# A change to a kernel

A Trainium2 kernel in raw Bass. Each change is traced through the code before it is run; then its result is given, and at the end why.

## The inputs

From the reference program:

~~~python
D_MODEL = 1024
BATCH = 1
SEQ = 256
DEPTH = 1
N_HEADS_ATTN = 8
HEAD_DIM = 64
ATTN_WIDTH = N_HEADS_ATTN * HEAD_DIM
IDX_HEADS = 8
IDX_DIM = 32
TOPK_MAX = 256
Q_BLOCK = 128
CONV_WIDTH = D_MODEL - ATTN_WIDTH
CONV_GROUPS = 8
CONV_K = 3
MIX_WIDTH = ATTN_WIDTH + CONV_WIDTH
ROPE_THETA = 500000.0
ROPE_DIM = HEAD_DIM // 4
D_FF = ((-(-8 * D_MODEL // 3)) + 255) // 256 * 256
DEEPNORM_ALPHA = (2.0 * DEPTH) ** 0.25
DEEPNORM_BETA = (8.0 * DEPTH) ** -0.25
EPS = 1e-5
NEG_INF = -1e30
IN_SPLITS = (ATTN_WIDTH, HEAD_DIM, HEAD_DIM, IDX_HEADS * IDX_DIM, IDX_DIM, IDX_HEADS,
             CONV_WIDTH, CONV_WIDTH, CONV_WIDTH)
IN_COLS = sum(IN_SPLITS)
DEPTH_2 = 2
N_MIXERS = 4
N_PER_MIXER = tuple((DEPTH_2 - m + N_MIXERS - 1) // N_MIXERS for m in range(N_MIXERS))
PLE_DIM = 256
ROPE_THETA_2 = 10000.0
EPS_2 = 1e-6
D_FF_2 = (-((-8 * D_MODEL) // 3) + 255) // 256 * 256
GLA_HEADS = 4
GLA_DK = D_MODEL // 2
GLA_DV = D_MODEL
GLA_HK = GLA_DK // GLA_HEADS
def setup_inputs(seed=0):
    out = dict(first_inputs(seed))
    for name, value in second_inputs(seed + 1).items():
        if name != "x":
            out[name + "_2"] = value
    return out
def setup_inputs(seed=0):
    import zlib
    import numpy as np
    out = dict(_drawn_inputs(seed))
    spreads = {}
    factors = {'ple_norm_2': 5.684,
     'gla_b_gate_f_2': 8.0,
     'gla_b_gate_b_2': 8.0,
     'diff_g_q_2': 3.644,
     'diff_g_k_2': 3.703,
     'diff_lam_q1_2': 2.864,
     'diff_lam_k1_2': 5.567,
     'diff_lam_k2_2': 6.176,
     'diff_g_sub_2': 2.796}
    for name, (base, spread) in spreads.items():
        noise = np.random.default_rng([zlib.crc32(name.encode()), seed]).standard_normal(out[name].shape)
        drawn = base * np.exp(spread * noise) if base else spread * noise
        out[name] = jnp.asarray(drawn.astype(out[name].dtype))
    for name, factor in factors.items():
        out[name] = (out[name] * factor).astype(out[name].dtype)
    return out
~~~

## The kernel

This version passes the check below. Parts that the changes do not touch are left out, as marked.

~~~python
from contextlib import ExitStack
import numpy as np
import concourse.bass as bass
from concourse import mybir
F32 = mybir.dt.float32
F32R = mybir.dt.float32r
ALU = mybir.AluOpType
ACT = mybir.ActivationFunctionType
AX = mybir.AxisListType.X
P = 128
T = 256
D = 1024
KT = D // P
# ... lines 14 to 18 left out
IH, ID = 8, 32
# ... lines 20 to 24 left out
RANK, TAU = 16, 16.0
# ... lines 26 to 28 left out
SLAB = 4096
# ... lines 30 to 40 left out
    at, n = {}, 0
    for name, k in rows:
        at[name] = n
# ... lines 44 to 78 left out
class Phase:
    def __init__(self, name, n, cols, tiles, dmas, by="split", loop=False, ahead=True, ring=True,
                 slot=None):
        self.name, self.n, self.cols, self.tiles, self.dmas = name, n, cols, tiles, dmas
        self.by, self.split, self.loop, self.ahead, self.ring = by, by == "split", loop, ahead, ring
        self.slot = slot
def plan():
# ... lines 86 to 88 left out
    direct = lambda name, slot: Phase(name, 1, SLAB, 4, 1, by="direct", ahead=False, slot=slot)
    phases = [
        ada(0), ada(1), ada(2), ada(3),
# ... lines 92 to 98 stand in the diff
        Phase("out2", 2, SLAB, 4, 1), *ffn(2), *ple(2),
    ]
# ... lines 101 to 103 left out
    slot_dmas, last = [0, 0], [None, None]
    for ph in phases:
        ph.s0, ph.j0, ph.tile0, ph.used0 = len(slabs), used["split"] // 4, tile, used[ph.by]
        if ph.slot is None:
            ph.slot = 1 - slot
        ph.landed, ph.free = [], []
# ... lines 110 to 121 left out
    for n, ph in enumerate(phases):
        ph.next = next((q for q in phases[n + 1:] if q.split), None) if ph.ahead else None
    return phases
PHASES = plan()
PH = {ph.name: ph for ph in PHASES}
class At:
    def __init__(self, i, it=None, b=None):
        self.i, self.it, self.b = i, it, b
        self.parity = i % 2 if it is None else (1 + b) % 2
    def of(self, values):
        if self.it is None:
            return values[self.i]
        step = values[3 + self.b] - values[1 + self.b]
        return self.it * step + values[1 + self.b]
    def lin(self, base, per):
        return base + self.i * per if self.it is None else self.it * (2 * per) + (base + (1 + self.b) * per)
# ... lines 138 to 149 left out
def wait(eng, sem, value):
    if not isinstance(value, int) or value > 0:
        eng.wait_ge(sem, value)
class Steps:
    def __init__(self, eng, own):
        self.eng, self.own, self.n = eng, own, {}
    def seen(self, sem, k=1):
        self.n[sem.name] = self.n.get(sem.name, 0) + k
    def next(self, sem, k=1):
        self.seen(sem, k)
        self.eng.wait_ge(sem, self.n[sem.name])
# ... lines 161 to 163 left out
    def did(self, ins, sem=None):
        sem = sem or self.own
        self.seen(sem)
        ins.then_inc(sem, 1)
    def link(self, ins, sem=None):
        self.did(ins, sem)
        self.again(sem)
class Banks:
    def __init__(self, pe):
        self.pe, self.n, self.last = pe, {}, {}
    def settle(self, b):
        if b.name in self.last:
            self.pe.wait_ge(*self.last[b.name])
    def claim(self, b, sem):
        self.settle(b)
        self.n[sem.name] = self.n.get(sem.name, 0) + 1
        self.last[b.name] = (sem, self.n[sem.name])
        return self.n[sem.name]
    def skip(self, b, sem, total):
        self.n[sem.name] = max(self.n.get(sem.name, 0), total)
        self.last[b.name] = (sem, total)
def build(nc, a, out):
    ctx = ExitStack()
    with ctx:
# ... lines 188 to 203 left out
        ones = sb("ones", P)
# ... lines 205 to 218 left out
        res = sb("res", KT * T)
        om = sb("om", KT * T)
        ohi, olo = sb("ohi", KT * T, F32R), sb("olo", KT * T, F32R)
        p_hi, p_lo = sb("p_hi", 2 * 2 * T, F32R), sb("p_lo", 2 * 2 * T, F32R)
        mean = sb("mean", T)
        sq_sum = sb("sq_sum", T)
        rstd = sb("rstd", T + 2)
        work = sb("work", 2048)
        acthi, actlo = sb("acthi", FT * T, F32R), sb("actlo", FT * T, F32R)
        U = place["acthi"]
# ... lines 229 to 231 left out
        macc0 = [sb(f"macc{i}", 512, at=place["om"] + 512 * i) for i in range(4)]
        acc_a, acc_b, acc_c = sb("acc_a", 512, at=place["mean"]), sb("acc_b", 512, at=place["wgate"]), sb("acc_c", 512, at=U + 10248)
        rows_a, rows_b, rows_c = (sb(f"rows_{n}", P, at=U + 1024 + P * i) for i, n in enumerate("abc"))
        early = [sb(f"early{i}", SLAB, at=U + 1408 + SLAB * i) for i in range(2)]
# ... lines 236 to 246 left out
        W = place["work"]
# ... lines 248 to 250 left out
        dsq = sb("dsq", 2 * T, at=W)
        gsq = sb("gsq", 2 * T, at=W + 1024)
        om_next = sb("om_next", 2 * T, at=W + 512)
        xhi, dhi = sb("xhi", KT * T, F32R, at=U + 2048), sb("dhi", KT * T, F32R, at=U + 6144)
        xlo = sb("xlo", KT * T, F32R, at=place["om"])
        gt, sg = sb("gt", 2 * T, at=W), sb("sg", 2 * T, at=W + 512)
        ut, prod = sb("ut", 2 * T, at=W + 1024), sb("prod", 2 * T, at=W + 1536)
# ... lines 258 to 277 left out
        G = [ctx.enter_context(nc.psum_tensor(f"gemm{i}", [P, 512], F32)) for i in range(4)]
        X = [ctx.enter_context(nc.psum_tensor(f"aux{i}", [P, 512], F32)) for i in range(4)]
# ... lines 280 to 284 left out
        sq_added = sem("sq_added")
# ... lines 286 to 293 left out
        tile_done = sem("tile_done")
        dve_read = sem("dve_read")
# ... lines 296 to 298 left out
        om_ready, ohi_ready, olo_ready = sem("om_ready"), sem("ohi_ready"), sem("olo_ready")
        sq_ready, stat_done, sd_ready = sem("sq_ready"), sem("stat_done"), sem("sd_ready")
        squares_summed = sem("squares_summed")
        mean_done, mean_ready, mean_squared, centered, normed, res_ready = (
            sem("mean_done"), sem("mean_ready"), sem("mean_squared"), sem("centered"), sem("normed"), sem("res_ready"))
# ... lines 304 to 314 left out
        gate_in, up_in, silu_done, prod_done, acthi_ready, actlo_ready = (
            sem("gate_in"), sem("up_in"), sem("silu_done"), sem("prod_done"), sem("acthi_ready"), sem("actlo_ready"))
        pp_ready, ple_in, ple_sig, ple_prod = sem("pp_ready"), sem("ple_in"), sem("ple_sig"), sem("ple_prod")
        ple_added = sem("ple_added")
# ... lines 319 to 336 left out
        def B(name, t=0, n=1):
            return cols_b[:, COL_B[name] + t:COL_B[name] + t + n]
        def tl(buf, t, n=1, w=T):
            if isinstance(t, int):
                return buf[:, t * w:(t + n) * w]
            return buf[:, bass.ds(t * w, n * w)]
        def bc(ap, n):
            w = ap.shape[1]
            return ap.rearrange("p (r n) -> p r n", r=1).to_broadcast([P, n, w])
        def v3(ap, n):
            return ap.rearrange("p (r n) -> p r n", r=n)
# ... lines 348 to 363 left out
        def gate_up(wg, cg, wu, cu):
# ... lines 365 to 368 left out
        def down(w):
# ... lines 370 to 405 left out
        def bank_of(ph, at, t):
            if ph.tiles == 2:
                return G[2 * at.parity + t], 512
# ... lines 409 to 425 stand in the diff
        def _(sp):
            sp.dma_start(rows_c[0:KT, :], a["c"][0].rearrange("(r n) -> r n", n=P)).then_inc(c_in, 16)
# ... lines 428 to 433 left out
            def load_x():
                sp.dma_start(v3(xin[:, :], 2), a["x"][0].rearrange("(t p) n -> p t n", p=P)).then_inc(x_in, 16)
# ... lines 436 to 446 left out
            for ph in PHASES:
# ... lines 448 to 452 left out
                def load(at, ph=ph):
                    slot = (ph.slot + at.parity) % 2
                    if ph.free[0 if at.it is not None else at.i] is not None:
                        by = {f[0] for f in (ph.free[1:] if at.it is not None else [ph.free[at.i]])}
                        assert len(by) == 1
                        done = reader_done[by.pop()]
# ... lines 459 to 477 left out
        def _(pool):
# ... lines 479 to 526 left out
            def add_square(m, a0, slots, parity, n=None):
                wait(pool, sq_added, m + a0)
                src = tl(slots, parity)
                if isinstance(m, int) and m == 0:
                    pool.tensor_copy(sq_sum[:, :], src).then_inc(sq_added, 1)
                else:
                    last = isinstance(m, int) and m == KT - 1
                    pool.tensor_tensor(sq_sum[:, :], sq_sum[:, :], src, ALU.add).then_inc(
                        squares_summed if last else sq_added, 1)
            def sum_squares_early(name):
                n, a0, ph = me.n.get(sq_ready.name, 0), me.n.get(sq_added.name, 0), PH[name]
                def body(at):
                    for t in range(ph.tiles):
                        m = at.lin(t, ph.tiles)
                        pool.wait_ge(sq_ready, m + (n + 1))
                        add_square(m, a0, dsq, t % 2 if ph.tiles > 1 else at.parity)
                rounds(pool, ph, body)
                me.seen(sq_ready, KT)
                me.seen(sq_added, KT - 1)
# ... lines 546 to 562 stand in the diff
            def layer_sums(name):
                n = me.n.get(ln_sq_ready.name, 0)
                for t in range(1, KT - 1):
                    pool.wait_ge(dve_read, FIRST_RES[name] + t + 1)
# ... lines 567 to 574 left out
            pool.wait_ge(tile_done, PH["down0"].tile0)
# ... lines 576 to 610 left out
        def _(act):
# ... lines 612 to 629 left out
            def split(ph, at, q):
# ... lines 631 to 634 left out
                act.activation(whi[hslot][:, q * w:(q + 1) * w], raw[slot][:, q * w:(q + 1) * w],
                               ACT.Copy).then_inc(hi_ready, 1)
            def ahead(ph, at, q):
                nxt = follow(ph, at)
                if nxt is None:
                    return
                if q == 0:
                    wait(act, tile_done, at.lin(ph.tile0, ph.tiles))
                split(*nxt, q)
            def high_and_square(m, o, a0, src, hi, slots, parity):
                wait(act, om_ready, m + (o + 1))
# ... lines 646 to 653 stand in the diff
                if free:
                    wait(act, tile_done, free)
# ... lines 656 to 673 left out
            def squares(groups, src, buf):
# ... lines 675 to 685 left out
            for t in range(KT):
                me.did(act.activation(tl(om, t), tl(res, t), ACT.Identity, bias=mod[:, t:t + 1],
                                      scale=mod[:, 8 + t:9 + t]), om_ready)
            def tile_square(freed):
                def after(at, t, tiles):
                    m = at.lin(t, tiles)
                    wait(act, dve_read, m + (freed + 1))
                    act.activation(tl(ln_sq, m), tl(res, m), ACT.Square, scale=D ** -0.5).then_inc(ln_sq_ready, 1)
                return after
            def evac(dst_of, sem_, scale_of=None):
                def one(ph, at, t):
                    wait(act, tile_done, at.lin(ph.tile0 + t + 1, ph.tiles))
                    bank, n = bank_of(ph, at, t)
                    kw = {"scale": scale_of(t)} if scale_of else {}
                    me.did(act.activation(dst_of(at, t), bank[:, 0:n], ACT.Copy, **kw), sem_)
                return one
            def gemm(name, one=None, after=None):
# ... lines 703 to 709 stand in the diff
                        if after:
                            after(at, t)
                rounds(act, ph, body)
            def split_all(name, free=None, qs=range(4)):
                if free:
                    wait(act, tile_done, PH[free].tile0 + 4)
                for q in qs:
                    split(PH[name], At(0), q)
            def take(name, t, dst, ready):
                wait(act, tile_done, PH[name].tile0 + t + 1)
# ... lines 720 to 735 left out
            me.did(act.activation(v3(vtok[:, :], 2)[:, :, HD:72], tok[:, :, HD:72], ACT.Copy,
                                  scale=IH ** -0.5 * ID ** -0.5), v_src)
# ... lines 738 to 807 left out
            high_parts(6, 7, 2, 3)
# ... lines 809 to 828 stand in the diff
                        me.did(act.activation(tl(res, t), tl(res, t), ACT.Identity, bias=b[:, t:t + 1],
                                              scale=g[:, t:t + 1]), res_ready)
# ... lines 831 to 833 left out
            def ffn(k):
                n0 = FT * k
                def high(n, t, j):
                    wait(act, prod_done, n + 1)
                    act.activation(tl(acthi, t), tl(prod, j), ACT.Copy).then_inc(acthi_ready, 1)
                def after(at, t):
                    if t % 2 == 0:
                        return
                    j = t // 2
                    n, m = at.lin(n0 + j, 2), at.lin(j, 2)
                    wait(act, gate_in, n + 1)
                    wait(act, prod_done, n - 1)
                    act.activation(tl(sg, j), tl(gt, j), ACT.Silu).then_inc(silu_done, 1)
                    if not (isinstance(m, int) and m == 0):
                        high(n - 1, m - 1, 1 - j)
                gemm(f"gate_up{k}", after=after)
                high(n0 + FT - 1, FT - 1, 1)
                log_exp()
# ... lines 852 to 867 stand in the diff
            for d in range(2):
# ... lines 869 to 894 left out
            for h in range(GH + 1):
# ... lines 896 to 898 left out
                if h == 0:
                    wait(act, tile_done, PH["gla_r"].tile0 + 8)
                else:
                    act.wait_ge(go_read, h)
# ... lines 903 to 930 stand in the diff
                    buf = d_q if base == 0 else d_k
                    if t % 2 == 1:
                        r = base + 2 * at.i + t // 2
                        act.wait_ge(qk_src, 2 * r + 2)
                        if r >= 2:
                            act.wait_ge(qk_stat, r - 1)
                        me.did(act.activation(tl(d_sq, r % 2, w=512), tl(buf, 2 * (r - base), 2), ACT.Square), qk_sq)
                    if t == 3:
                        r = base + 2 * at.i
                        if r >= 2:
                            act.wait_ge(qk_normed, r)
                        roots([(X[n], tl(d_rs, n, w=512)) for n in range(2)], 1.0 / HD, 1, qk_stat, qk_sd)
                gemm(name, after=after)
            gemm("diff_v", evac(v_dst(d_v), v_ready, v_scale))
            for i in range(NH + 1):
# ... lines 946 to 959 left out
                if i >= 1:
# ... lines 961 to 963 left out
                    me.did(act.activation(tl(d_pt, (i - 1) % 2, w=512), X[(i - 1) % 2][:, :], ACT.Copy), pt_ready)
# ... lines 965 to 971 stand in the diff
            for n in range(4):
                w = 256 if n < 3 else P
                act.wait_ge(out_done, min(2 * n + 2, KT - 1))
                act.activation(v3(o_tok[:, :], 2)[:, :, 256 * n:256 * n + w], v3(X[(n + 1) % 4][:, :], 2)[:, :, 0:w],
                               ACT.Copy).then_inc(out_read, 1)
        @block.vector
        def _(dve):
            me = Steps(dve, dve_step)
            def low(ph, at, q):
                slot, w = (ph.slot + at.parity) % 2, ph.cols // 4
                hslot = (ph.j0 + at.parity) % 2
                dve.wait_ge(hi_ready, at.lin(4 * ph.j0 + q + 1, 4))
                dve.tensor_tensor(wlo[hslot][:, q * w:(q + 1) * w], raw[slot][:, q * w:(q + 1) * w],
                                  whi[hslot][:, q * w:(q + 1) * w].bitcast(F32), ALU.subtract).then_inc(lo_ready, 1)
            def gemm(name, one=None, after=None, unroll=False):
                ph = PH[name]
                def body(at):
# ... lines 989 to 995 stand in the diff
                            one(at, t, bank_of(ph, at, t)[0])
                        if after:
                            after(at, t)
                if unroll:
                    for i in range(ph.n):
# ... lines 1001 to 1006 stand in the diff
                if free:
                    wait(dve, tile_done, free)
                def rest(t):
                    me.next(ohi_ready)
                    me.did(low_part(t, tl(om, t), hi, lo), olo_ready)
                last = None
                for t in order:
# ... lines 1014 to 1016 left out
                    last = t
# ... lines 1018 to 1140 left out
            def mix_norm(*tiles):
                for t in tiles:
                    if t % 2 == 0:
                        me.next(sd_ready)
                    gain = A("attn_norm_g", t) if t < 4 else A("conv_norm_g", t - 4)
# ... lines 1146 to 1194 left out
            me.link(dve.tensor_tensor(lam[:, 4:5], lam[:, 3:4], lam[:, 2:3], ALU.subtract))
            me.link(dve.tensor_scalar(lam[:, 4:5], lam[:, 4:5], -LAMBDA_INIT, None, ALU.add))
# ... lines 1197 to 1205 stand in the diff
                        g = mod[:, gate + m:gate + m + 1] if isinstance(m, int) else mod[:, bass.ds(m + gate, 1)]
# ... lines 1207 to 1214 stand in the diff
                me.link(dve.tensor_tensor(mod[:, 24:40], X[3][:, 24:40], A("b_ada", 24, 16), ALU.add), mod_read)
                me.link(dve.tensor_scalar(mod[:, 32:40], mod[:, 32:40], 1.0, None, ALU.add))
# ... lines 1217 to 1227 left out
            def layer_norm(n):
                me.again(dve_read)
                me.next(mean_done)
                me.link(dve.tensor_scalar(mean[:, :], X[0][:, 0:T], 1.0 / D, None, ALU.mult), mean_ready)
# ... lines 1232 to 1280 stand in the diff
                n0 = FT * k
                def one(at, t, bank):
                    j = t // 2
                    n = at.lin(n0 + j, 2)
                    wait(dve, silu_done if t % 2 == 0 else prod_done, n - 1)
# ... lines 1286 to 1290 left out
                    ins.then_inc(gate_in if t % 2 == 0 else up_in, 1)
                def part_beside(at, t):
                    if t == 3 and 1 <= at.i <= 2 * PARTS:
                        modulate_part(6 * PARTS + at.i - 1)
                gemm(f"gate_up{k}", one, None if k else part_beside, unroll=k == 0)
# ... lines 1296 to 1302 stand in the diff
                    c = COL_B["ple_norm_2"] + KT * (k - 1)
                    gain = cols_b[:, c + m:c + m + 1] if isinstance(m, int) else cols_b[:, bass.ds(m + c, 1)]
                    dve.wait_ge(dve_read, at.lin(d + 1, 1))
                    dve.tensor_scalar(tl(om, m), tl(res, m), gain, None, ALU.mult).then_inc(om_ready, 1)
                    dve.wait_ge(ohi_ready, at.lin(h + 1, 1))
                    dve.tensor_tensor(tl(olo, m), tl(om, m), tl(ohi, m).bitcast(F32), ALU.subtract).then_inc(olo_ready, 1)
                def inputs(at, t):
                    if at.it is not None or at.i:
                        return
                    for layer in range(2):
                        me.next(p_trans)
# ... lines 1314 to 1353 stand in the diff
            for q in range(4):
                low(PH["gla_k"], At(0), q)
# ... lines 1356 to 1360 left out
            def scaled(buf, ready, k=None):
# ... lines 1362 to 1371 left out
                wait(dve, tile_done, PH["gla_q"].tile0 + t + 1)
# ... lines 1373 to 1436 left out
            def make(t):
# ... lines 1438 to 1441 left out
                return dve.scalar_tensor_tensor(tl(om, t), tl(g_r, t), B("gla_g_out_2", t % 2), tl(g_rs, t // 2),
                                                ALU.mult, ALU.mult)
# ... lines 1444 to 1452 stand in the diff
            def normalize(r):
                me.next(qk_sd)
# ... lines 1455 to 1465 left out
            for base, name in ((0, "diff_q"), (4, "diff_k")):
                def after(at, t, base=base):
                    r = base + 2 * at.i
                    if t == 1 and r:
                        turn(r - 2)
                    if t == 3:
                        if r:
                            turn(r - 1)
                        normalize(r)
                        normalize(r + 1)
# ... lines 1476 to 1502 left out
                    me.next(pv_done)
                    me.did(dve.tensor_copy(tl(d_o, i - 3), X[2 + (i - 3) % 2][:, 0:T]), mixed_ready)
# ... lines 1505 to 1510 stand in the diff
            dve.wait_ge(out_done, KT)
            dve.tensor_copy(v3(o_tok[:, :], 2)[:, :, D - P:D], v3(G[0][:, :], 2)[:, :, 0:P]).then_inc(last_read, 1)
        @block.tensor
        def _(pe):
            banks = Banks(pe)
            me = Steps(pe, None)
            def three(dst, st_hi, st_lo, mv_hi, mv_lo, start, stop_):
                pe.matmul(dst, st_hi, mv_hi, start=start, stop=False)
                pe.matmul(dst, st_hi, mv_lo, start=False, stop=False)
                return pe.matmul(dst, st_lo, mv_hi, start=False, stop=stop_)
            def slab_view(ph, buf, shape):
                if shape == "gate_up":
                    return buf[:, :].rearrange("p (k g n) -> p k g n", k=KT, g=2)
# ... lines 1524 to 1530 stand in the diff
                    if before:
                        before(at)
                    hslot = (ph.j0 + at.parity) % 2
# ... lines 1534 to 1539 stand in the diff
                            by = gate_in if t % 2 == 0 else up_in
                            if first:
                                banks.claim(bank, by)
                            else:
                                wait(pe, by, at.lin(FT * int(name[-1]) + t // 2 - 1, 2))
                        elif shape == "down" and not first:
                            wait(pe, freed, at.lin(base - 1, 1))
# ... lines 1547 to 1596 left out
            def keep_warm(bank, n, moving=None):
                moving = const[:, 0:512] if moving is None else moving
                banks.settle(bank)
                for _ in range(n):
                    pe.matmul(bank[:, 0:moving.shape[1]], ones[:, :], moving, start=True, stop=True)
# ... lines 1602 to 1756 left out
            def next_operand():
# ... lines 1758 to 1771 stand in the diff
            STREAM = [banks.n[dve_read.name]]
            def out_columns(i, ts, ks, first, last):
                ph = PH["out0"]
                hi, lo = (slab_view(ph, b[(ph.j0 + i) % 2], "plain") for b in (whi, wlo))
                for t in ts:
                    if first:
                        banks.claim(G[t], dve_read)
                    for n, k in enumerate(ks):
                        if t == 0 and i == 0:
                            pe.wait_ge(olo_ready, OUT_ORDER.index(k) + 1)
# ... lines 1782 to 1795 left out
            def ffn(k, stat):
                def after(at, t):
                    if stat and t == 0 and at.it is None and at.i == 0:
                        stats()
# ... lines 1800 to 1823 left out
            def ple(k):
                start = next_operand()
                gemm(f"ple_proj{k}", pp_ready, shape="ple")
# ... lines 1827 to 1836 stand in the diff
            pe.wait_ge(landed[slot], ph.landed[0])
            banks.claim(X[1], z_ready)
            for k in range(KT):
                pe.wait_ge(olo_ready, start + k + 1)
# ... lines 1841 to 1861 left out
            def outputs(h):
# ... lines 1863 to 1865 left out
                first = True
                for e in range(2):
                    for tt in range(TT):
# ... lines 1869 to 1872 left out
                        first = False
# ... lines 1874 to 1935 left out
            start = next_operand()
# ... lines 1937 to 1943 stand in the diff
                    if t == 3:
                        if r:
                            partners(r - 1)
                        block_sums(r)
                        block_sums(r + 1)
# ... lines 1949 to 2016 left out
~~~

## The check

Each version is built for the chip and then run in the instruction-level simulator with its race detector on. The run must end, and the outputs must be finite and agree with the reference within bounds. A version can fail by a data race, a semaphore race, a deadlock, NaN or inf, wrong values, a read of memory that it has not written, or a refusal by the build. The simulator fills memory that was never written with NaN and refuses most reads of bytes that still belong to an earlier tile.

## Change 1, to the kernel above

~~~diff
--- before.py
+++ after.py
@@ -92,7 +92,7 @@
         Phase("in_kv", 1, 8 * KV, 0, 1, by="kv", ahead=False, slot=0),
         direct("in_q", 1), direct("in_gc", 0), direct("in_hc", 1), direct("in_gb", 0),
         Phase("out0", 2, SLAB, 4, 1, slot=1), *ffn(0),
-        Phase("gla_z", 1, 8 * 3 * RANK, 0, 2, by="pe"), Phase("gla_q", 1, SLAB, 4, 1),
+        Phase("gla_q", 1, SLAB, 4, 1), Phase("gla_z", 1, 8 * 3 * RANK, 0, 2, by="pe"),
         Phase("gla_k", 1, SLAB, 4, 1), Phase("gla_v", 2, SLAB, 2, 1), Phase("gla_r", 2, SLAB, 4, 1),
         Phase("out1", 2, SLAB, 4, 1), *ffn(1), *ple(1),
         Phase("diff_q", 2, SLAB, 4, 1), Phase("diff_k", 2, SLAB, 4, 1), Phase("diff_v", 2, SLAB, 2, 1),
@@ -409,17 +409,30 @@
             if ph.tiles == 8:
                 return (G + X[1:])[t % 7], T
             return G[at.parity if ph.tiles == 1 else t], T
-        def quarters(ph, t):
-            early = {1: (4,), 2: (2, 2), 4: (2, 2, 0, 0), 8: (4,) + 7 * (0,)}
-            each = early[ph.tiles]
-            return range(sum(each[:t]), sum(each[:t + 1]))
+        WIDE = ("gate_up0", "out1", "out2")
+        EVICT_FIRST = ("out1", "out2", "ple_gate1", "ple_gate2")
+        DONE_BEFORE = {"gate_up0": 4, "gate_up1": 2, "gate_up2": 2, "diff_q": 2}
+        def quarters(ph, at, t, act=False):
+            first = isinstance(at.i, int) and at.i == 0
+            if first and ph.name in WIDE:
+                each = (4, 0, 0, 0)
+            elif ph.name in EVICT_FIRST:
+                each = (2, 0, 0, 0) if act else (1, 0, 0, 0)
+            else:
+                each = {1: (4,), 2: (2, 2), 4: (2, 2, 0, 0), 8: (4,) + 7 * (0,)}[ph.tiles]
+            done = DONE_BEFORE.get(ph.name, 0) if first else 0
+            return range(max(done, sum(each[:t])), sum(each[:t + 1]))
+        def quarter_between(ph, at, t, act=False):
+            if ph.name not in EVICT_FIRST or (at.i == 0 and ph.name in WIDE):
+                return ()
+            return {0: (2,), 1: (3,)}.get(t, ()) if act else {0: (1,), 1: (2,), 2: (3,)}.get(t, ())
         def follow(ph, at):
             if at.it is not None:
                 return ph, At(at.i + 1, at.it, at.b + 1)
             if at.i + 1 < ph.n:
                 return ph, At(at.i + 1)
             return (ph.next, At(0)) if ph.next else None
-        FIRST_RES = {"out0": 5, "down0": 5 + KT}
+        FIRST_RES = {"out0": 5, "down0": 5 + KT, "out1": 5 + 2 * KT + 8, "out2": 5 + 4 * KT + 8}
         reader_done = {"split": lo_ready, "mod": mod_done, "kv": kv_done, "direct": tile_done, "pe": z_done}
         block = ctx.enter_context(nc.Block())
         @block.sync
@@ -546,17 +559,22 @@
                 me.seen(squares_summed)
             def ple(k):
                 a0 = me.n.get(sq_added.name, 0)
-                for t in range(KT if k == 1 else KT - 1):
+                def square(m):
+                    me.next(sq_ready)
+                    add_square(m, a0, gsq, m % 2)
+                for t in range(KT - 1):
                     me.next(ple_sig)
                     if t == 0:
                         me.next(pp_ready, KT)
                     if t >= 2:
                         pool.wait_ge(ple_added, KT * (k - 1) + t - 1)
                     me.did(pool.tensor_tensor(tl(prod, t % 2), tl(sg, t % 2), tl(pp, t), ALU.mult), ple_prod)
-                    if k == 1:
-                        for m in {KT - 1: (t - 2, t - 1, t)}.get(t, (t - 2,) if t >= 2 else ()):
-                            me.next(sq_ready)
-                            add_square(m, a0, gsq, m % 2)
+                    if k == 1 and t:
+                        square(t - 1)
+                me.seen(ple_sig)
+                if k == 1:
+                    square(KT - 2)
+                    square(KT - 1)
                 if k == 1:
                     me.seen(sq_added, KT - 1)
                     me.seen(squares_summed)
@@ -646,8 +664,12 @@
                 act.activation(tl(hi, m), src, ACT.Copy).then_inc(ohi_ready, 1)
                 wait(act, sq_added, m + (a0 - 1))
                 act.activation(tl(slots, parity), tl(res, m), ACT.Square).then_inc(sq_ready, 1)
-            def next_seen():
-                for sem_ in (om_ready, ohi_ready, sq_ready):
+            def scaled_high_and_square(m, gain, a0, hi, slots):
+                act.activation(tl(hi, m), tl(res, m), ACT.Copy, scale=gain).then_inc(ohi_ready, 1)
+                wait(act, sq_added, m + (a0 - 1))
+                act.activation(tl(slots, m % 2), tl(res, m), ACT.Square).then_inc(sq_ready, 1)
+            def next_seen(scaled=False):
+                for sem_ in (ohi_ready, sq_ready) if scaled else (om_ready, ohi_ready, sq_ready):
                     me.seen(sem_, KT)
                 me.seen(sq_added, KT - 1)
             def prep(order=range(KT), free=None, squares=False, then=None, hi=ohi):
@@ -703,7 +725,7 @@
                 ph = PH[name]
                 def body(at):
                     for t in range(ph.tiles):
-                        for q in quarters(ph, t):
+                        for q in quarters(ph, at, t, act=True):
                             ahead(ph, at, q)
                         if one:
                             one(ph, at, t)
@@ -809,20 +831,29 @@
             square0 = tile_square(FIRST_RES["out0"])
             gemm("out0", after=lambda at, t: square0(at, t, 4))
             def layer_norm(n, squares):
-                me.next(mean_ready)
-                me.did(act.activation(sq_sum[:, :], mean[:, :], ACT.Square), mean_squared)
+                if n == 0:
+                    ahead(PH["gate_up0"], At(0), 0)
+                me.next(mean_done)
+                me.did(act.activation(sq_sum[:, :], X[0][:, 0:T], ACT.Square, scale=1.0 / D), mean_squared)
+                me.seen(mean_done)
                 me.next(var_ready)
                 me.link(act.activation(rstd[:, 0:T], rstd[:, 0:T], ACT.Ln))
                 me.did(act.activation(rstd[:, 0:T], rstd[:, 0:T], ACT.Exp, scale=-0.5), sd_ready)
                 wait(act, tile_done, PH["out0" if n == 0 else "down0"].tile0 + 8)
                 g, b = (fold[:, 0:8], fold[:, 8:16]) if n == 0 else (fold[:, 32:40], fold[:, 40:48])
                 for t in range(KT):
-                    if t % 2 == 0:
+                    if t in (0, 1, 2, 4, 6):
                         me.next(normed)
                     me.did(act.activation(tl(ohi, t), tl(res, t), ACT.Identity, bias=b[:, t:t + 1], scale=g[:, t:t + 1]),
                            ohi_ready)
                     me.did(act.activation(tl(om, t), tl(res, t), ACT.Identity, bias=b[:, t:t + 1], scale=g[:, t:t + 1]),
                            om_ready)
+                if n == 0:
+                    for q in range(1, 4):
+                        ahead(PH["gate_up0"], At(0), q)
+                    return
+                scale_residual(1, squares)
+            def scale_residual(n, squares):
                 g, b = (fold[:, 16:24], fold[:, 24:32]) if n == 0 else (A("ln2_g", 0, 8), A("ln2_b", 0, 8))
                 for t in range(KT + 1):
                     if t < KT:
@@ -852,16 +883,29 @@
                 o, a0 = me.n.get(om_ready.name, 0), me.n.get(sq_added.name, 0)
                 early = lambda at, t: high_and_square(at.i, o, a0, tl(om, at.i), ohi, dsq, at.parity)
                 square0 = tile_square(FIRST_RES["down0"])
-                gemm(f"down{k}", after=early if k else lambda at, t: square0(at, t, 1))
+                def scaled_then_square(at, t):
+                    if at.it is None and at.i == 0:
+                        scale_residual(0, False)
+                    square0(at, t, 1)
+                gemm(f"down{k}", after=early if k else scaled_then_square)
                 if k:
                     next_seen()
             layer_norm(0, False)
             ffn(0)
             layer_norm(1, True)
-            def out_gemm(name):
-                o, a0 = me.n.get(om_ready.name, 0), me.n.get(sq_added.name, 0)
-                gemm(name, after=lambda at, t: high_and_square(4 * at.i + t, o, a0, tl(om_next, t % 2), ohi, dsq, t % 2))
-                next_seen()
+            def out_gemm(name, row):
+                a0, ph = me.n.get(sq_added.name, 0), PH[name]
+                def after(at, t):
+                    m = 4 * at.i + t
+                    act.wait_ge(dve_read, FIRST_RES[name] + m + 1)
+                    scaled_high_and_square(m, B("norm_ffn_2", row + m), a0, ohi, dsq)
+                    for q in quarter_between(ph, at, t, act=True):
+                        ahead(ph, at, q)
+                gemm(name, after=after)
+                next_seen(scaled=True)
+            def next_quarters(name):
+                for q in range(DONE_BEFORE[name]):
+                    ahead(PH[name], At(0), q)
             gemm("gla_q")
             root(X[0], T + 2, 1.0 / D, 1, rstd[:, :])
             gemm("gla_k")
@@ -903,28 +947,31 @@
                     me.did(act.activation(tl(g_sq, 2 * h - 2, 2), tl(g_o, 2 * h - 2, 2), ACT.Square), sq_ready)
             roots([(G[n], g_rs[:, 512 * n:512 * n + 512]) for n in range(2)], 1.0 / GDV, 1)
             prep(hi=xhi, free=PH["gla_r"].tile0 + 8)
-            out_gemm("out1")
+            out_gemm("out1", 0)
             def ple(k):
                 gemm(f"ple_proj{k}", evac(lambda at, t: tl(pp, t), pp_ready))
                 root(X[0], T, 1.0 / D, 1, rstd[:, 0:T])
                 def after(at, t):
-                    n = KT * (k - 1) + 4 * at.i + t
+                    m = 4 * at.i + t
+                    n = KT * (k - 1) + m
                     act.wait_ge(ple_in, n + 1)
-                    wait(act, ple_prod, n - 1)
+                    wait(act, ple_prod, n - k)
                     act.activation(tl(sg, t % 2), tl(gt, t % 2), ACT.Sigmoid).then_inc(ple_sig, 1)
-                    m = 4 * at.i + t
-                    if early and m:
-                        high_and_square(m - 1, o, a0, tl(om, m - 1), dhi, gsq, (m - 1) % 2)
-                o, a0 = me.n.get(om_ready.name, 0), me.n.get(sq_added.name, 0)
-                early = k == 1
+                    for q in quarter_between(ph, at, t, act=True):
+                        ahead(ph, at, q)
+                    if k == 1:
+                        act.wait_ge(ple_added, m + 1)
+                        scaled_high_and_square(m, B("norm_mix_2", KT + m), a0, dhi, gsq)
+                a0, ph = me.n.get(sq_added.name, 0), PH[f"ple_gate{k}"]
                 gemm(f"ple_gate{k}", after=after)
-                if early:
-                    high_and_square(KT - 1, o, a0, tl(om, KT - 1), dhi, gsq, 1)
-                    next_seen()
+                if k == 1:
+                    next_seen(scaled=True)
+            next_quarters("gate_up1")
             root(X[0], T, 1.0 / D, 1, rstd[:, 0:T])
             ffn(1)
             ple(1)
             log_exp()
+            next_quarters("diff_q")
             root(X[0], T + 2, 1.0 / D, 1, rstd[:, :])
             for base, name in ((0, "diff_q"), (4, "diff_k")):
                 def after(at, t, base=base):
@@ -965,7 +1012,8 @@
             squares((2, 3), d_o, d_nsq)
             roots([(G[g], tl(d_nsq, 2 * g, 2)) for g in range(4)], 1.0 / (2 * HD), 1)
             prep(hi=xhi, free=PH["diff_v"].tile0 + 4)
-            out_gemm("out2")
+            out_gemm("out2", KT)
+            next_quarters("gate_up2")
             root(X[0], T, 1.0 / D, 1, rstd[:, 0:T])
             ffn(2)
             ple(2)
@@ -989,7 +1037,7 @@
                     for t in range(ph.tiles):
                         nxt = follow(ph, at)
                         if nxt is not None:
-                            for q in quarters(ph, t):
+                            for q in quarters(ph, at, t):
                                 low(*nxt, q)
                         if one:
                             wait(dve, tile_done, at.lin(ph.tile0 + t + 1, ph.tiles))
@@ -1001,6 +1049,16 @@
                         body(At(i))
                 else:
                     rounds(dve, ph, body)
+            def low_between(ph, at, t):
+                nxt = follow(ph, at)
+                if nxt is not None:
+                    for q in quarter_between(ph, at, t):
+                        low(*nxt, q)
+            def next_lows(name):
+                for q in range(DONE_BEFORE[name]):
+                    low(*follow(PH[name], At(0)), q)
+            def scaled_low(m, gain, hi, lo):
+                return dve.scalar_tensor_tensor(tl(lo, m), tl(res, m), gain, tl(hi, m).bitcast(F32), ALU.mult, ALU.subtract)
             def low_part(m, src, hi, lo):
                 return dve.tensor_tensor(tl(lo, m), src, tl(hi, m).bitcast(F32), ALU.subtract)
             def prep(make, order=range(KT), free=None, hi=ohi, lo=olo):
@@ -1197,9 +1255,11 @@
             me.did(dve.tensor_scalar(lam[:, 5:6], B("diff_g_sub_2"), 1.0 - LAMBDA_INIT, None, ALU.mult))
             dve.wait_ge(res_scaled, 1)
             me.seen(pv_done, NH)
-            def residual(tiles, gate=None):
+            def residual(tiles, gate=None, scaled=0):
                 def one(at, t, bank):
                     m = at.lin(t, tiles)
+                    if scaled and isinstance(m, int) and m == 0:
+                        dve.wait_ge(res_ready, scaled)
                     if gate is None:
                         ins = dve.tensor_tensor(tl(res, m), bank[:, 0:T], tl(res, m), ALU.add)
                     else:
@@ -1207,8 +1267,8 @@
                         ins = dve.scalar_tensor_tensor(tl(res, m), bank[:, 0:T], g, tl(res, m), ALU.mult, ALU.add)
                     ins.then_inc(dve_read, 1)
                 return one
-            def add_to_residual(name, gate=None, after=None):
-                gemm(name, residual(PH[name].tiles, gate), after)
+            def add_to_residual(name, gate=None, after=None, scaled=0):
+                gemm(name, residual(PH[name].tiles, gate, scaled), after)
                 me.seen(dve_read, PH[name].tiles * PH[name].n)
             def second_fold():
                 dve.wait_ge(mod_done, 10)
@@ -1232,49 +1292,55 @@
                 def center(t):
                     me.did(dve.tensor_tensor(v3(tl(res, t, 2), 2), v3(tl(res, t, 2), 2), bc(mean[:, :], 2),
                                              ALU.subtract), centered)
-                def scale(t):
-                    me.did(dve.tensor_tensor(v3(tl(res, t, 2), 2), v3(tl(res, t, 2), 2), bc(rstd[:, 0:T], 2),
+                def scale(t, k):
+                    me.did(dve.tensor_tensor(v3(tl(res, t, k), k), v3(tl(res, t, k), k), bc(rstd[:, 0:T], k),
                                              ALU.mult), normed)
                 def rest(t):
                     me.next(om_ready)
                     me.next(ohi_ready)
                     me.did(low_part(t, tl(om, t), ohi, olo), olo_ready)
-                center(0)
+                me.next(mean_done)
                 me.next(mean_squared)
                 me.link(dve.tensor_tensor(rstd[:, 0:T], X[1][:, 0:T], sq_sum[:, :], ALU.subtract))
                 me.link(dve.tensor_scalar(rstd[:, 0:T], rstd[:, 0:T], 0.0, EPS1, ALU.max, ALU.add), var_ready)
+                center(0)
                 center(2)
                 me.next(sd_ready)
                 me.again(centered)
                 wait(dve, tile_done, PH["out0" if n == 0 else "down0"].tile0 + 8)
-                scale(0)
-                scale(2)
+                scale(0, 1)
+                scale(1, 1)
+                scale(2, 2)
+                rest(0)
                 center(4)
-                rest(0)
+                rest(1)
                 me.again(centered)
-                scale(4)
-                rest(1)
+                scale(4, 2)
+                rest(2)
                 center(6)
-                rest(2)
+                rest(3)
                 me.again(centered)
-                scale(6)
-                for t in range(3, KT):
+                scale(6, 2)
+                rest(4)
+                if n == 0:
+                    low(PH["gate_up0"], At(1), 0)
+                for t in range(5, KT):
                     rest(t)
+                if n == 0:
+                    for q in range(1, 4):
+                        low(PH["gate_up0"], At(1), q)
             def root():
                 me.next(sd_ready)
             def out_gemm(name, row):
-                d, l = me.n.get(dve_read.name, 0), me.n.get(olo_ready.name, 0)
+                assert me.n[dve_read.name] == FIRST_RES[name]
                 def rest(m):
                     me.next(ohi_ready)
-                    me.did(low_part(m, tl(om_next, m % 2), ohi, olo), olo_ready)
+                    me.did(scaled_low(m, B("norm_ffn_2", row + m), ohi, olo), olo_ready)
                 def after(at, t):
                     m = 4 * at.i + t
-                    dve.wait_ge(dve_read, d + m + 1)
-                    wait(dve, olo_ready, l + m - 1)
-                    me.did(dve.tensor_scalar(tl(om_next, m % 2), tl(res, m), B("norm_ffn_2", row + m), None, ALU.mult),
-                           om_ready)
                     if m:
                         rest(m - 1)
+                    low_between(PH[name], at, t)
                 add_to_residual(name, None, after)
                 rest(KT - 1)
             def ffn(k):
@@ -1296,7 +1362,6 @@
                 if k == 0:
                     dve.wait_ge(mod_done, 12)
                     me.link(dve.tensor_tensor(mod[:, 40:48], X[3][:, 40:48], A("b_ada", 40, 8), ALU.add), mod_read)
-                    dve.wait_ge(res_ready, KT)
                 d, h = me.n.get(dve_read.name, 0), me.n.get(ohi_ready.name, 0)
                 def early(at, t):
                     m = at.i
@@ -1314,40 +1379,35 @@
                         me.link(dve.tensor_copy(tl(p_hi, layer, w=512), X[2 + layer][:, :]))
                         me.did(dve.tensor_tensor(tl(p_lo, layer, w=512), X[2 + layer][:, :],
                                                  tl(p_hi, layer, w=512).bitcast(F32), ALU.subtract), p_read)
-                add_to_residual(f"down{k}", 40 if k == 0 else None, early if k else inputs)
+                add_to_residual(f"down{k}", 40 if k == 0 else None, early if k else inputs, 0 if k else KT)
                 if k:
                     for sem_ in (om_ready, ohi_ready, olo_ready):
                         me.seen(sem_, KT)
             def ple(k):
                 gemm(f"ple_proj{k}")
                 root()
+                ph = PH[f"ple_gate{k}"]
                 def rest(t):
                     me.next(ohi_ready)
-                    me.did(low_part(t, tl(om, t), dhi, xlo), olo_ready)
+                    me.did(scaled_low(t, B("norm_mix_2", KT + t), dhi, xlo), olo_ready)
                 def add(t):
-                    if k == 2 and t == KT - 1:
-                        dve.wait_ge(ple_sig, 2 * KT)
+                    if t == KT - 1:
+                        dve.wait_ge(ple_sig, k * KT)
                         me.link(dve.tensor_tensor(tl(prod, t % 2), tl(sg, t % 2), tl(pp, t), ALU.mult))
                     else:
                         me.next(ple_prod)
-                    ins = dve.tensor_tensor(tl(res, t), tl(res, t), tl(prod, t % 2), ALU.add)
-                    if k == 2:
-                        me.did(ins, ple_added)
-                        return
-                    me.link(ins, ple_added)
-                    me.did(dve.tensor_scalar(tl(om, t), tl(res, t), B("norm_mix_2", KT + t), None, ALU.mult), om_ready)
-                    if t:
-                        rest(t - 1)
-                    if t == KT - 1:
-                        rest(t)
+                    me.did(dve.tensor_tensor(tl(res, t), tl(res, t), tl(prod, t % 2), ALU.add), ple_added)
                 def one(at, t, bank):
                     m = 4 * at.i + t
                     wait(dve, ple_sig, KT * (k - 1) + m - 1)
                     me.did(dve.tensor_tensor(tl(gt, t % 2), bank[:, 0:T], rstd[:, 0:T], ALU.mult), ple_in)
-                    if m:
-                        add(m - 1)
+                    if k == 1 and m:
+                        rest(m - 1)
+                    low_between(ph, at, t)
+                    add(m)
                 gemm(f"ple_gate{k}", one)
-                add(KT - 1)
+                if k == 1:
+                    rest(KT - 1)
             layer_norm(0)
             ffn(0)
             layer_norm(1)
@@ -1444,9 +1504,11 @@
             prep(make, free=PH["gla_r"].tile0 + 8, hi=xhi, lo=xlo)
             dve.wait_ge(res_ready, 2 * KT)
             out_gemm("out1", 0)
+            next_lows("gate_up1")
             root()
             ffn(1)
             ple(1)
+            next_lows("diff_q")
             root()
             def pair(r):
                 return tl(d_q, 2 * r, 2) if r < 4 else tl(d_k, 2 * r - 8, 2)
@@ -1505,6 +1567,7 @@
             me.again(mixed_ready)
             prep(group_make(d_o, d_nsq, lambda t: lam[:, 5:6]), free=PH["diff_v"].tile0 + 4, hi=xhi, lo=xlo)
             out_gemm("out2", KT)
+            next_lows("gate_up2")
             root()
             ffn(2)
             ple(2)
@@ -1524,7 +1587,7 @@
                 k = {"down": FT, "ple": 2}.get(shape, KT)
                 return buf[:, 0:ph.cols].rearrange("p (k n) -> p k n", k=k)
             def gemm(name, freed, shape="plain", olo_from=None, order=range(KT), after=None, before=None,
-                     operand=(ohi, olo)):
+                     operand=(ohi, olo), wide=6):
                 ph = PH[name]
                 base = banks.n.get(freed.name, 0) if freed is not None else 0
                 def body(at):
@@ -1534,6 +1597,27 @@
                     hi, lo = (slab_view(ph, b[hslot], shape) for b in (whi, wlo))
                     pe.wait_ge(lo_ready, at.lin(4 * (ph.j0 + 1), 4))
                     first = isinstance(at.i, int) and at.i == 0
+                    def slab_tile(v, t, k):
+                        if shape == "gate_up":
+                            return v[:, k, t % 2, (t // 2) * P:(t // 2 + 1) * P]
+                        return v[:, k, t * P:(t + 1) * P]
+                    if first and ph.name in WIDE:
+                        for n_, k in enumerate(order):
+                            for t in range(ph.tiles) if n_ < wide else (0,):
+                                if t == 0:
+                                    pe.wait_ge(olo_ready, olo_from + n_ + 1)
+                                if n_ == 0:
+                                    banks.claim(G[t], (gate_in if t % 2 == 0 else up_in) if shape == "gate_up" else freed)
+                                ins = three(G[t][:, 0:T], slab_tile(hi, t, k), slab_tile(lo, t, k),
+                                            *[tl(b, k) for b in operand], n_ == 0, n_ == KT - 1)
+                        for t in range(ph.tiles):
+                            for n_ in range(wide, KT) if t else ():
+                                ins = three(G[t][:, 0:T], slab_tile(hi, t, order[n_]), slab_tile(lo, t, order[n_]),
+                                            *[tl(b, order[n_]) for b in operand], False, n_ == KT - 1)
+                            ins.then_inc(tile_done, 1)
+                            if after:
+                                after(at, t)
+                        return
                     for t in range(ph.tiles):
                         bank, n = bank_of(ph, at, t)
                         if shape == "gate_up":
@@ -1758,14 +1842,15 @@
                 OPERANDS[0] += KT
                 return OPERANDS[0]
             def first_sums():
-                banks.claim(X[0], mean_ready)
+                banks.settle(X[0])
                 banks.claim(X[1], var_ready)
+                banks.last[X[0].name] = banks.last[X[1].name]
                 me.next(sums_ready)
                 pe.matmul(X[0][:, 0:T], ones[:, :], mean[:, :], start=True, stop=False)
                 pe.matmul(X[1][:, 0:T], ones[:, :], sq_sum[:, :], start=True, stop=False)
             def layer_norm():
                 pe.wait_ge(dve_read, STREAM[0] + KT)
-                pe.matmul(X[0][:, 0:T], ones[:, :], tl(res, KT - 1), start=False, stop=True)
+                pe.matmul(X[0][:, 0:T], ones[:, :], tl(res, KT - 1), start=False, stop=True).then_inc(mean_done, 1)
                 me.next(ln_sq_ready, KT)
                 pe.matmul(X[1][:, 0:T], ones[:, :], tl(ln_sq, KT - 1), start=False, stop=True).then_inc(mean_done, 1)
             OPERANDS = [0]
@@ -1827,10 +1912,10 @@
                 stats()
                 gemm(f"ple_gate{k}", ple_in, olo_from=start)
             layer_norm()
-            keep_warm(X[2], 5)
+            keep_warm(X[2], 4)
             ffn(0, False)
             layer_norm()
-            keep_warm(X[2], 5)
+            keep_warm(X[2], 4)
             start = next_operand()
             ph = PH["gla_z"]
             slot = ph.slot
@@ -1937,7 +2022,7 @@
             for base, name in ((0, "diff_q"), (4, "diff_k")):
                 def after(at, t, base=base):
                     r = base + 2 * at.i
-                    if r == 0 and t == 0:
+                    if r == 0 and t == 1:
                         stats(tok=True)
                     if t == 1 and r:
                         partners(r - 2)
~~~

### Trace

1. The diff in order.
   - Plan: `gla_q` goes before `gla_z`, swapping the raw slots of both.
   - `quarters` takes `at` and `act`; new `quarter_between`, `DONE_BEFORE`, `WIDE`, `FIRST_RES` entries.
   - Pool `ple`: seven products, squares reordered.
   - ACT: `scaled_high_and_square` (no `om_ready`); layer_norm reads X[0] itself; `scale_residual(0)` moves into `down0`; quarters of slab 1 run early.
   - DVE: `scaled_low`, late `res_ready` wait, finer `scale`, low parts placed between, DVE takes product 7 in both ple rounds.
   - PE: wide first slab over G[0..3], `mean_done` raised twice, X[0] claim replaced, warm count 4, `diff_q` stats at t == 1.

2. Plan swap. Three one-slab phases alternate s, 1-s, s, so `gla_k` keeps its slot. `gla_z` now waits for the last `down0` slab's `lo_ready`; `gla_q` waits for the one before. Neither wait depends on PE reaching z. `gla_v` follows z by `z_done`. PE takes `ph.slot` and `ph.landed[0]` from the plan. The `down0` successor with `split` is `gla_q` either way. The slot update is left out, but all users read the same table.

3. Quarter counts. For `gate_up0` At(0), each = (4,0,0,0) and done = 4, so every t gives range(4,4): none. ACT did q0 at the start of layer_norm and q1-3 after the `om` tiles; DVE did q0 after `rest(4)` and q1-3 at the end: four each. For `gate_up1`, done = 2: t0 empty, t1 gives 2,3, t2 and t3 empty, plus two from `next_quarters`/`next_lows`. `out1` At(0) has all four at t0 and an empty between. `out1` At(1): ACT 0,1 then 2 then 3; DVE 0, then 1,2,3. No quarter is doubled or missing.

4. Can early splitting overwrite `whi` still in use? `gate_up0` At(1) shares the hslot of `out0` At(1). `ahead` at q == 0 waits `tile_done` for `ph.tile0`, so all eight out0 tiles are done. DVE writes `wlo` after `hi_ready`, which follows that wait. `gate_up1`, `gate_up2` and `diff_q` have the same shape. `ple_gate2` has no successor, and both helpers test for None.

5. layer_norm. PE's X[0] final matmul raises `mean_done` to n+1, the X[1] one to n+2. ACT waits n+1, squares X[0] into `sq_sum`, then calls `seen`. Does PE still read `sq_sum`? That matmul was issued before the X[0] final one, and matmuls complete in program order, so n+1 covers it. DVE waits n+1 for `mean`, then n+2 before reading X[1] and before `center(0)`, so PE's read of `res` tile 7 and ACT's squares (through `ln_sq_ready`) are over.

6. X[0] release: `banks.last[X[0].name]` becomes the `var_ready` claim. DVE raises that after `mean_ready` and after `me.next(mean_squared)`, so both X[0] readers have finished before PE reuses the bank.

7. Do ACT and DVE touch X[0] together? Both start on `mean_done` n+1: ACT `Square` from X[0], DVE `tensor_scalar` from X[0]. Nothing orders the two reads. The Trainium skill's PSUM page says that two engines reading one bank and quadrant together raise a collision on silicon. Neither instruction writes X[0], so the bytes have no unordered write; whether the race detector counts read against read is not shown. This stays an open risk rather than a proven failure.

8. `normed`: ACT waits at t = 0,1,2,4,6, five; DVE issues scale(0,1), (1,1), (2,2), (4,2), (6,2), five. Each scale follows `again(centered)` for its tiles. `rest(0)` needs ACT's tile 0 only, after the first `normed`. No cycle.

9. `scale_residual(0)`: moved to `down0` At(0) after ACT's four quarters. DVE does its four lows, waits for the tile, then `dve.wait_ge(res_ready, scaled)` with 8. ACT raises 8 before `square0` waits on `dve_read`. m = 0 is an int, so the wait is emitted. DVE's later wait for 2*KT still matches.

10. `out1`. `FIRST_RES` is 5+16+8 = 29, and 45 for out2 (29+8+8). The intermediate eight are left out; DVE asserts the number. At m = 0, DVE adds `res`, raises `dve_read` to 30; ACT waits 30, writes `ohi`, squares; DVE's next trip calls `rest(0)` after `ohi_ready`. The DVE read of its own `res` write is ordered through ACT. At m = 4, ACT does q0,q1 before waiting; DVE does q0, adds tile 4, then rest(3), already produced. m = 7 closes with `rest(KT - 1)`. Both `om_ready` producer and `seen` counts were removed together.

11. Operands: ACT `Copy` with `scale=gain`, a [P,1] AP. A pointer scale is supported by ACTIVATE, and immediate or pointer forms work for any table. `scalar_tensor_tensor` (res*gain - hi) has SBUF inputs starting at partition 0. `xlo` aliases `om`, which ple no longer writes, while `ple_gate1` reads `ohi`/`olo`.

12. ple(1), m = 0: DVE `ple_in` 1, ACT sigmoid, pool product, DVE add raises `ple_added` 1, ACT squares. m = 3: ACT waits `ple_prod` 2 (slot 1's former reader, product 1). Pool in trip 3 writes product 3 after `ple_added` 2, then square(2). m = 7: ACT waits `sq_added` a0+6, raised by pool square(5) in trip 6; DVE waits `ple_sig` 8 and forms its own product. Squares 6 and 7 follow after the loop. No cycle.

13. ple(2): round one gives seven `ple_prod`. ACT waits n-k = 8+m-2 = m+6; product m-2 is count 7+(m-1) = m+6, exact. At m = 0 it is weak (6), but ffn(2) has reused `sg` with its own waits between.

14. PE wide: n_ = 0..5 runs four tiles, n_ = 6,7 tile 0; the last `ins` is tile 0, k = 7, which receives `tile_done`. Tiles 1-3 then add n_ = 6,7. Starts and stops fall once per bank, in four different banks. Claims run gate_in 1, up_in 1, gate_in 2, up_in 2, as the usual path numbers them. The callers' `olo_from` is left out.

15. `diff_q` stats at t == 1: tiles 0 and 1 need only `lo_ready`, `olo_ready` and banks freed through `ple_in`; ACT and DVE `root` precede their gemm but PE does not wait on them there. It closes.

16. No printed line shows a certain fault. The riskiest new access is ACT's X[0] read beside DVE's; for reuse it is closed by the `var_ready` claim, while simultaneous reading is not ordered. Second is the `FIRST_RES` assertion. The forecast is a pass, with a bank conflict as the main alternative.

Verdict before the run: it passes the check (chance of passing: 75 in 100).

### Result

The version failed with a data race.

~~~text
PsumBankConflict: PSUM bank conflict (core 0): Activation READ(aux0) and the earlier DVE READ(aux0) both use PSUM bank 4, partitions 0-31, and nothing orders them: the earlier instruction is DVE instruction #242 and engine Activation is only synchronized with DVE instructions through #241.
Prior Instruction I-3394 : DVE TensorScalarPtr wait:S[mean_done]>=1 out=[dt.float32@mean_78_set:[[256, 128], [1, 256]]] in=[dt.float32@aux0_set:[[512, 128], [1, 256]], 0.0009765625] op0=AluOpType.mult reverse0=False op1=AluOpType.bypass reverse1=False apply_transpose=False is_tensor_scalar_addr=False is_scalar_tensor_tensor=False is_tensor_tensor_scan=False negate_second_output=False  update:S[mean_ready]++1
Current Instruction I-1514 : ACT Activation wait:S[mean_done]>=1 out=[dt.float32@sq_sum_79_set:[[256, 128], [1, 256]]] in=[dt.float32@aux0_set:[[512, 128], [1, 256]], 0, 0.0009765625, 0] func=ActivationFunctionType.Square  update:S[mean_squared]++1
~~~

## Trying a fix

Step 7 found this fault: aux0 is X[0]; I-3394, the DVE `tensor_scalar`, and I-1514, the ACT `Square`, both wait for `mean_done` >= 1. One engine must read the bank; ACT can square `mean` after `mean_ready`, as before. No other printed changed pair shares a bank.

~~~diff
--- before.py
+++ after.py
@@ -834,7 +834,6 @@
                 if n == 0:
                     ahead(PH["gate_up0"], At(0), 0)
-                me.next(mean_done)
-                me.did(act.activation(sq_sum[:, :], X[0][:, 0:T], ACT.Square, scale=1.0 / D), mean_squared)
-                me.seen(mean_done)
+                me.next(mean_ready)
+                me.did(act.activation(sq_sum[:, :], mean[:, :], ACT.Square), mean_squared)
                 me.next(var_ready)
                 me.link(act.activation(rstd[:, 0:T], rstd[:, 0:T], ACT.Ln))
~~~

ACT no longer touches X[0], and `mean_ready` follows the first `mean_done`, so PE has finished reading `sq_sum` before ACT overwrites it. DVE still waits for the second `mean_done` before X[1], and `var_ready` still covers its X[0] read. ACT's `mean_ready` count grows by one per layer_norm. The remaining risk is a later fault that the first stop hid, in the wide slabs, the early quarters or ple; the printed counts there agree. Chance of passing: 72 in 100.

The patched version passed the check.

The run confirms that the patched version ends race-free with matching outputs; it was not run on a chip. This cures the fault, giving up ACT's direct read of X[0]. The `var_ready` claim on X[0] stays, though `mean_ready` would now suffice. "No other printed changed pair shares a bank" is too wide: in the new wide slabs PE writes and DVE reads G[0..3], ordered by `tile_done` and the claims. "One engine must read the bank" is too strict: both may read it if a wait orders the two reads. "ACT no longer touches X[0]" holds inside `layer_norm`; other ACT lines still pass X[0] to `root`.

## Why change 1 failed

Two different engines on one PSUM bank and quadrant must be ordered, reads against reads included: the Trainium skill's PSUM page. Before the change only DVE read X[0] in `layer_norm`: ACT waited with `me.next(mean_ready)` and read `mean` from SBUF. The change dropped that wait and let ACT read X[0] on the same `mean_done` count that releases DVE's read, with no wait between the two.

A chip is exposed too: the skill measured ScalarE-read with VectorE-read there raising `PSUM_COLLISION`, with mostly wrong data. Nothing keeps this pair apart in time on a chip; whether it overlaps there was not run.

The trace in hindsight. Step 7 found the exact pair and cited the skill correctly. It then left the pair as "an open risk rather than a proven failure", because "whether the race detector counts read against read is not shown". The cited page includes reads against reads, and nothing printed exempted this pair. The message shows that the check counts two unordered reads of one bank as a conflict.

Step 16 repeats the error: "No printed line shows a certain fault", although step 7 had just written "Nothing orders the two reads". It did rank this pair as the riskiest access, above the `FIRST_RES` assertion, but still forecast a pass.

Step 6 is sound about reuse of the bank by PE; it says nothing of the two readers against each other. The patched version keeps that claim and passes.

To carry over. When a change lets a second engine read or write a PSUM bank directly, look for a wait that orders it against the first engine's accesses. Two engines whose reads of one bank and quadrant are released by the same matmul increment, with no wait between them, conflict even though neither writes.
